# A change to a kernel

A Trainium2 kernel in Tile for eight cores. Each change is traced through the code before it is run; then its result is given, and at the end why.

## The inputs

From the reference program:

~~~python
D_MODEL = 1024
BATCH = 1
SEQ = 512
DEPTH = 2
GRID_W = 64
CTX_LEN = 256
ROPE_THETA = 10000.0
NORM_EPS = 1e-6
SUBLN_EPS = 1e-5
LN_EPS = 1e-5
Q_BLOCK = 128
A_GROUPS = 8
A_WIDTH = D_MODEL // 2
A_GROUP_DIM = A_WIDTH // A_GROUPS
A_CHUNK = 128
B_HEADS = 4
B_HEAD_DIM = 64
B_V_DIM = 2 * B_HEAD_DIM
B_WIDTH = B_HEADS * B_V_DIM
B_QK = B_HEADS * 2 * B_HEAD_DIM
EVEN_IN = 3 * A_WIDTH + 2 * B_QK + 2 * B_WIDTH
EVEN_MIX = A_WIDTH + B_WIDTH
EVEN_SPLITS = (A_WIDTH, 2 * A_WIDTH, 3 * A_WIDTH, 3 * A_WIDTH + B_QK,
               3 * A_WIDTH + 2 * B_QK, 3 * A_WIDTH + 2 * B_QK + B_WIDTH)
C_HEADS = 8
C_NOPE = 128
C_ROPE = 64
C_V = 128
C_Q_RANK = 256
C_KV_RANK = 128
C_WIDTH = C_HEADS * C_V
ODD_IN = C_Q_RANK + C_KV_RANK + C_ROPE + C_WIDTH
ODD_SPLITS = (C_Q_RANK, C_Q_RANK + C_KV_RANK, C_Q_RANK + C_KV_RANK + C_ROPE)
N_EVEN = (DEPTH + 1) // 2
N_ODD = DEPTH // 2
kernel_name = 'hybrid_gmlp_diffattn_mla_prefix_dit'
F32 = jnp.float32
~~~

The reference program's inputs, by name, type and shape, before any split over the cores:

~~~text
x: bfloat16 [1, 512, 1024]
c: bfloat16 [1, 1024]
ctx: bfloat16 [1, 256, 1024]
c_ctx: bfloat16 [1024]
norm_w: bfloat16 [2, 1024]
ada_w: bfloat16 [2, 1024, 3072]
ada_b: bfloat16 [2, 3072]
even_w_in: bfloat16 [1, 1024, 3584]
a_ws: bfloat16 [1, 8, 128, 128]
a_bs: bfloat16 [1, 8, 128]
a_ln_w: bfloat16 [1, 512]
a_ln_b: bfloat16 [1, 512]
b_lq1: bfloat16 [1, 64]
b_lk1: bfloat16 [1, 64]
b_lq2: bfloat16 [1, 64]
b_lk2: bfloat16 [1, 64]
b_subln_w: bfloat16 [1, 128]
even_w_out: bfloat16 [1, 1024, 1024]
odd_w_in: bfloat16 [1, 1024, 1472]
c_q_norm_w: bfloat16 [1, 256]
c_wq_b: bfloat16 [1, 256, 1536]
c_kv_norm_w: bfloat16 [1, 128]
c_wkv_b: bfloat16 [1, 128, 2048]
odd_w_out: bfloat16 [1, 1024, 1024]
final_w: bfloat16 [1024]
~~~

## The kernel

This version passes the check below. Parts that the changes do not touch are left out, as marked.

~~~python
import math
import numpy as np
import concourse.bass as bass
from concourse import mybir
from concourse.libnrt import PhysicalAddress, get_dma_mask_from_physical, logical_to_physical_core_id
BF = mybir.dt.bfloat16
FH = mybir.dt.float16
F32 = mybir.dt.float32
ACT = mybir.ActivationFunctionType
OP = mybir.AluOpType
AX = mybir.AxisListType
GROUPS = [list(range(8))]
CORES = ("core_a", "core_b", "hbm")
PAIRS = ("core_a", "core_b")
P = 128
LAM_INIT = 0.8 - 0.6 * math.exp(-0.3 * 0)
def input_shard_spec():
    return {
        "ada_w": (None, None, CORES),
        "ada_b": (None, CORES),
        "c_wq_b": (None, None, CORES),
        "c_wkv_b": (None, None, CORES),
        "a_ws": (None, PAIRS, None, None),
        "a_bs": (None, PAIRS, None),
        "a_ln_w": (None, PAIRS),
        "a_ln_b": (None, PAIRS),
    }
def _tables():
# ... lines 29 to 32 left out
    cols = np.arange(gw)[:, None] * inv[None, :]
    def part(fn, neg=False):
        a = np.ones((64, 8))
        b = np.ones((64, 64))
        for d in range(64):
            f = d % 16
            sg = -1.0 if (neg and (d % 32) < 16) else 1.0
            if d < 32:
                a[d] = sg * fn(rows[:, f])
            else:
                b[d] = sg * fn(cols[:, f])
        return a, b
# ... lines 45 to 81 left out
def kernel(tc, ins, outs):
# ... lines 83 to 87 left out
    E = mybir.EngineType
    def after(dma, inst):
        tc.add_manual_dep(dma.ins, inst.ins.name,
                          mybir.DependencyInfo(mybir.DependencyClass.Sync, mybir.DependencyReason.DATA),
                          reason="paced load")
    from contextlib import ExitStack
    with ExitStack() as st:
        sb = st.enter_context(tc.sbuf_pool(name="sb", bufs=1))
        wk = st.enter_context(tc.sbuf_pool(name="wk", bufs=2))
        pbig = st.enter_context(tc.psum_pool(name="pbig", bufs=2))
        pacc = st.enter_context(tc.psum_pool(name="pacc", bufs=2))
        ptr = st.enter_context(tc.psum_pool(name="ptr", bufs=1))
        pts = st.enter_context(tc.psum_pool(name="pts", bufs=1))
        st.enter_context(tc.manual_schedule(engines={E.PE, E.Activation, E.DVE, E.Pool, E.SP}))
        def big(name, shape=(P, 2, 512), dt=F32):
            return pbig.tile(list(shape), dt, name=name, tag="big")
        def acc(name, shape=(P, 512), dt=F32):
            return pacc.tile(list(shape), dt, name=name, tag="acc")
        turn = [0]
        def trp(name, shape, dt=F32):
            n = int(np.prod(shape[1:])) * mybir.dt.size(dt)
            turn[0] ^= 1
            if turn[0] or n > 1536:
                turn[0] = 1
                return ptr.tile(list(shape), dt, name=name, tag="tr")
            return pts.tile(list(shape), dt, name=name, tag="ts")
        dz = sb.tile([P, P], BF, name="dz")
        def warm(n, out):
            for _ in range(n):
                nc.tensor.matmul(out, dz[:], dz[:], start=True, stop=True)
        def tile(name, shape, dt=F32, tag=None):
            return sb.tile(list(shape), dt, name=name, tag=tag or name)
        mm = nc.tensor.matmul
        V, A, G = nc.vector, nc.scalar, nc.gpsimd
# ... lines 122 to 127 left out
        A.dma_start(out=cond[:, 0, :], in_=ins["c"][0].rearrange("(p k) -> p k", k=8))
        A.dma_start(out=cond[:, 1, :], in_=ins["c_ctx"].rearrange("(p k) -> p k", k=8))
        A.dma_start(out=cmat[:], in_=c_mat[:, 0:2 * P])
# ... lines 131 to 133 left out
        G.dma_start(out=rowsA[0:16, :], in_=ins["norm_w"].rearrange("l (b c) -> (l b) c", c=P))
        G.dma_start(out=rowsA[16:22, :], in_=ins["ada_b"].rearrange("l (b c) -> (l b) c", c=P))
# ... lines 136 to 145 left out
        SRC = {"au": 0, "av": 1, "az": 2, "q": 3, "k": 4, "bv": 5, "bz": 6}
        W = {}
        def load_seg(nm):
            W[nm] = tile("W_" + nm, [P, 8, P], BF)
            return nc.sync.dma_start(out=W[nm][:], in_=wv[:, :, SRC[nm], bass.ds(hb, 1), :].rearrange("p k h c -> p k (h c)"))
# ... lines 151 to 171 left out
        idb = tile("idb", [P, P], BF)
        def rsqrt_sum(out, ss, eps):
            G.tensor_scalar(out=out, in0=ss, scalar1=eps, scalar2=None, op0=OP.add)
            G.tensor_tensor(out=out, in0=out, in1=mhalf[0:ss.shape[0], 0:ss.shape[-1]], op=OP.pow)
# ... lines 176 to 179 left out
        A.activation(out=cth[:], in_=condf[:], func=ACT.Tanh, scale=0.5)
        V.scalar_tensor_tensor(out=condf[:], in0=cth[:], scalar=1.0, in1=condf[:], op0=OP.add, op1=OP.mult)
        sc = tile("sc", [P, 8, 2], FH)
        V.tensor_scalar(out=sc[:], in0=condf[:].rearrange("p c k -> p k c"), scalar1=0.5, scalar2=None, op0=OP.mult)
        kps = ptr.tile([P, 384], F32, name="ps_k", tag="tr")
        warm(40, kps[:, 0:P])
        def ada_mm(w, pool_tile):
            pm = pool_tile[:, 0:6].rearrange("p (a b) -> p a b", a=3)
            for j in range(3):
                for k in range(8):
                    mm(pm[:, j, :], w[:, k, j * P:(j + 1) * P], sc[:, k, :], start=(k == 0), stop=(k == 7))
            return pm
        def ada_mine(pm, layer):
            mine = tile("mine%d" % layer, [P, 3, 2])
            i = V.tensor_tensor(out=mine[:], in0=pm,
                                in1=vcA[:, 16 + 3 * layer:19 + 3 * layer].unsqueeze(2).to_broadcast([P, 3, 2]), op=OP.add)
            return mine, i
# ... lines 197 to 200 left out
        pm0 = ada_mm(ada0, pts.tile([P, 8], F32, name="pm0", tag="ts"))
# ... lines 202 to 217 left out
        def x_sq(t, eng):
            junk = wk.tile([P, 1024], BF, name="junk", tag="junk")
            if eng is A:
                A.activation(out=junk[:], in_=xt[:, t, :], func=ACT.Square, accum_out=ss0[:, t:t + 1])
            else:
                V.scalar_tensor_tensor(out=junk[:], in0=xt[:, t, :], scalar=1.0, in1=xt[:, t, :], op0=OP.mult, op1=OP.mult,
                                       accum_out=ss0[:, t:t + 1])
        def x_h(t):
            xh[t] = wk.tile([P, 1024], FH, name="xh", tag="xh", bufs=3)
            V.tensor_scalar(out=xh[t][:], in0=xt[:, t, :], scalar1=r0[:, t:t + 1], scalar2=32.0, op0=OP.mult, op1=OP.mult)
        def x_tr(t):
            for k in range(8):
                nc.tensor.transpose(xp[t][:, k, :], xh[t][:, k * P:(k + 1) * P], idh)
# ... lines 231 to 253 left out
        G.dma_start(out=rowsB[0:1, :], in_=ins["b_subln_w"][:, :])
        G.dma_start(out=rowsB[1:2, :], in_=ins["a_ln_w"][:, :])
        G.dma_start(out=bs2[:], in_=ins["a_bs"][0])
        G.dma_start(out=sel2[:], in_=c_mat[0:2, 2 * P:3 * P])
        G.dma_start(out=lnb[:], in_=ins["a_ln_b"][:, :].to_broadcast([P, P]))
# ... lines 259 to 261 left out
        V.scalar_tensor_tensor(out=s0[:], in0=m0[:, 8:16, :], scalar=1.0,
                               in1=vcA[:, 0:8].unsqueeze(2).to_broadcast([P, 8, 2]), op0=OP.add, op1=OP.mult)
# ... lines 264 to 266 left out
        krps = pts.tile([P, 256], F32, name="ps_kr", tag="ts")
        qps = acc("ps_q", (P, 384))
        kcp = big("kcp")
        def k_lat(k):
            mm(kps[:, 0:256], W["k"][:, k, :], xm[:, k, 0:256], start=(k == 0), stop=(k == 7))
        def k_ctx(k):
            mm(kcp[:, 0, 0:P], W["k"][:, k, :], xm[:, k, 256:384], start=(k == 0), stop=(k == 7))
        def k_rot(k):
            mm(krps[:], Wkr[:, k, :], xm[:, k, 0:256], start=(k == 0), stop=(k == 7))
        def q_all(k):
            mm(qps[:], W["q"][:, k, :], xm[:, k, :], start=(k == 0), stop=(k == 7))
# ... lines 278 to 293 left out
        def proj(ps, seg, ks=range(8)):
            for k in ks:
                mm(ps, W[seg][:, k, :], xm[:, k, :], start=(k == 0), stop=(k == 7))
        def rope(t1in, t2in, sn, dst):
            t1 = wk.tile([P, 256], F32, name="t1", tag="t1")
            V.tensor_tensor(out=t1[:], in0=t1in, in1=cosF, op=OP.mult)
            t2 = wk.tile([P, 256], F32, name="t2", tag="t2")
            V.tensor_tensor(out=t2[:], in0=t2in(), in1=sn, op=OP.mult)
            return V.tensor_tensor(out=dst[:, 0:256], in0=t1[:], in1=t2[:], op=OP.add)
# ... lines 303 to 319 left out
        def send_cols(buf, t):
            return buf[:, 4 * t:4 * t + 4, 0:32] if t < 2 else buf[:, :, 32:48]
        def tok_cols(ap, t):
            return ap.rearrange("p (s j) -> p s j", j=32 if t < 2 else 16)
        sm, es, S0, Ot = {}, {}, {}, {}
        def at_s(t, hfs=(0, 1), ms_=(0, 1)):
            if t not in S0:
                S0[t] = [big("S"), big("S")]
            for m in ms_:
                for hf in hfs:
                    ql = qT[64 * m:64 * m + 64, t * P:(t + 1) * P]
                    lo, hi = (0, 384) if t < 2 else (256, 384)
                    mm(S0[t][m][:, hf, 0:hi - lo], ql, kT[hf][64 * m:64 * m + 64, lo:hi], start=True, stop=True)
        nm8s = {}
        def at_s2():
            S = big("S", (P, 2, 4, P))
            for m in range(2):
                for hf in range(2):
                    mm(S[:, m, hf, :], qT[64 * m:64 * m + 64, 256:384], kT[hf][64 * m:64 * m + 64, 256:384], start=True, stop=True)
            S0[2] = [S[:, m, 0:2, :] for m in range(2)]
            S0["c"] = S
        def at_max2():
            nm = wk.tile([P, 2], F32, name="nm2", tag="nm2")
            V.reduce_max(out=nm[:], in_=S0["c"][:, :, 0:2, :].rearrange("p m h k -> p m (h k)"), axis=AX.X, negate=True)
            nm8 = wk.tile([P, 2], F32, name="nm28", tag="nm28")
            V.tensor_scalar(out=nm8[:], in0=nm[:], scalar1=0.125, scalar2=None, op0=OP.mult)
            for m in range(2):
                nm8s[2, m] = nm8[:, m:m + 1]
        def at_max(t, m):
            n = 384 if t < 2 else 128
            nm = wk.tile([P, 1], F32, name="nm", tag="nm", bufs=4)
            V.reduce_max(out=nm[:], in_=S0[t][m][:, :, 0:n], axis=AX.XY, negate=True)
            nm8 = wk.tile([P, 1], F32, name="nm8", tag="nm8", bufs=4)
            V.tensor_scalar(out=nm8[:], in0=nm[:], scalar1=0.125, scalar2=None, op0=OP.mult)
            nm8s[t, m] = nm8[:]
        def at_exp(t, m):
            n = 384 if t < 2 else 128
            if m == 0:
                sm[t] = wk.tile([P, 2], F32, name="sm", tag="sm")
            e = wk.tile([P, 2, 384], FH, name="e%d" % m, tag="e%d" % m)
            A.activation(out=e[:, :, 0:n], in_=S0[t][m][:, :, 0:n], func=ACT.Exp, scale=0.125, bias=nm8s[t, m],
                         accum_out=sm[t][:, m:m + 1])
            es[t, m] = e
        D0 = {}
        rcs = {}
        def at_rc(t):
            rcs[t] = wk.tile([P, 2], F32, name="rc", tag="rc")
            V.reciprocal(rcs[t][:], sm[t][:])
        def at_diag(t):
            if t not in rcs:
                at_rc(t)
            rc = rcs[t]
            D = wk.tile([P, 2, P], BF, name="D", tag="D")
            V.tensor_scalar(out=D[:, 0, :], in0=idb[:], scalar1=rc[:, 0:1], scalar2=None, op0=OP.mult)
            V.tensor_scalar(out=D[:, 1, :], in0=idb[:], scalar1=rc[:, 1:2], scalar2=nlam[:], op0=OP.mult, op1=OP.mult)
            D0[t] = D
        pTs = {}
        def at_tr(t, ev=(None, None)):
            pTs[t] = wk.tile([P, 2, 3, P], BF, name="pT", tag="pT")
# ... lines 379 to 389 left out
        def at_ev(t, tps0, hf, eng):
            hn = 3 if t < 2 else 1
            if t == 2:
                A.copy(pTs[t][:, :, 0, :], tps0[2][:])
            elif eng is A:
                A.copy(pTs[t][:, hf, 0:hn, :], tps0[hf][:, 0:hn, :])
            else:
                V.tensor_copy(pTs[t][:, hf, 0:hn, :], tps0[hf][:, 0:hn, :])
        def at_o(t, O):
            n = 3 if t < 2 else 1
            for hf in range(2):
                for i in range(n):
                    mm(O[:], pTs[t][:, hf, i, :], Vt[hf][:, i if t < 2 else 2, :], start=(hf == 0 and i == 0), stop=(hf == 1 and i == n - 1))
            Ot[t] = O
        def osq(t):
            so = wk.tile([P, 1], F32, name="so", tag="so")
            j2 = wk.tile([P, P], F32, name="j2", tag="j2")
            A.activation(out=j2[:], in_=Ot[t][:], func=ACT.Square, accum_out=so[:])
            ro = wk.tile([P, 1], F32, name="ro", tag="ro")
            rsqrt_sum(ro[:], so[:], 128e-5)
            return ro
        def o_on(t, ro):
            on = wk.tile([P, P], FH, name="on", tag="on")
            A.activation(out=on[:], in_=Ot[t][:], func=ACT.Copy, scale=ro[:])
            return on
        def o_tr(t, on):
            op_ = acc("onT", (P, P), FH)
            nc.tensor.transpose(op_[:], on[:], idh)
            return op_
        def o_send(t, op_):
            return V.scalar_tensor_tensor(out=send_cols(sendB, t), in0=tok_cols(op_[:], t), scalar=wsub[:],
                                          in1=tok_cols(zg[:, t * P:(t + 1) * P], t), op0=OP.mult, op1=OP.mult)
        def expand(name, src, dt=F32, eng=G):
            t = tile(name, [P, 8, 2, 48], dt)
            for f in range(2):
                eng.tensor_copy(t[:, :, f, 0:32], src[:, :, 0:1].to_broadcast([P, 8, 32]))
                eng.tensor_copy(t[:, :, f, 32:48], src[:, :, 1:2].to_broadcast([P, 8, 16]))
            return t[:].rearrange("p k f j -> p k (f j)")
        def pair_send(cc, sem, dst, src):
            for arm in tc.SwitchCoreId([E.Pool], n=256):
                rank = arm.logical % 8
                pa = PhysicalAddress.from_phys(logical_to_physical_core_id(arm.logical - rank + (rank ^ 1), arm.node_id_4), node_id=arm.node_id_4)
                cc.remote_dma(dst, src, remote_sem=sem, pid=pa.pnc, routing_id=pa.rid,
                              dma_engine_mask=get_dma_mask_from_physical(arm.pa.phys, pa.phys))
# ... lines 434 to 439 left out
        W1 = tile("W1", [P, 8, 448], BF)
        w1v = ins["odd_w_in"][0].rearrange("(k p) c -> p k c", p=P)
        with tc.collective(replica_groups=GROUPS, shared_outs=[kT[1][:], Vt[1][:], stall[:], ev1[:], rec[:]], sems=5) as cc:
# ... lines 443 to 449 left out
            pre = wk.tile([P, 256], FH, name="pre", tag="pre")
# ... lines 451 to 465 left out
            ps_au = pts.tile([P, 384], F32, name="ps_au", tag="ts")
# ... lines 467 to 470 left out
            for t in range(3):
                j2 = wk.tile([P, P], F32, name="j2", tag="j2")
# ... lines 473 to 477 left out
            ps_v = ptr.tile([P, 3, P], F32, name="ps_v", tag="tr")
# ... lines 479 to 485 left out
            for i in range(4):
                d = nc.sync.dma_start(out=Wo[i // 2][:, 2 * (i % 2):2 * (i % 2) + 2, :], in_=wov[:, 2 * i:2 * i + 2, :])
                if i == 0:
                    after(d, gate_w)
                    nc.sync.dma_start(out=rowsC[0:2, :], in_=ins["c_q_norm_w"][0].rearrange("(b c) -> b c", c=P))
                    nc.sync.dma_start(out=rowsC[2:3, :], in_=ins["c_kv_norm_w"][:, :])
                    nc.sync.dma_start(out=rowsC[3:11, :], in_=ins["final_w"].rearrange("(b c) -> b c", c=P))
                if i == 2:
                    nc.sync.dma_start(out=cm2[:], in_=c_mat[:, 2 * P:5 * P])
                    for f in range(2):
                        nc.sync.dma_start(out=xown[48 * f:48 * f + 32, :], in_=xo_l[bass.ds(pid, 1), f, :, :].rearrange("s j d -> (s j) d"))
                        nc.sync.dma_start(out=xown[48 * f + 32:48 * f + 48, :], in_=xo_c[bass.ds(pid, 1), f, :, :].rearrange("s j d -> (s j) d"))
            nc.sync.dma_start(out=ckr[:].rearrange("p a b -> p (a b)"), in_=c_kr[bass.ds(pid, 1), :, :].rearrange("s p c -> p (s c)"))
            gate_v = V.tensor_copy(Vt[0][:], ps_v[:])
            pair_send(cc, rv, Vt[1][:], Vt[0][:])
            ps_az = pts.tile([P, 384], F32, name="ps_az", tag="ts")
            proj(ps_az[:], "az", range(0, 3))
            at_s(1, ms_=(0,))
            wsT = tile("wsT", [P, 2, P], BF)
            tp = acc("wstp", (P, 2, P), BF)
            for g in range(2):
                nc.tensor.transpose(tp[:, g, :], aws[:, g, :], idb[:])
            vr = ptr.tile([P, 2], BF, name="vrB", tag="tr")
# ... lines 509 to 513 left out
            cps = ptr.tile([P, P], F32, name="cps", tag="tr")
# ... lines 515 to 534 left out
            tza = wk.tile([P, 384], F32, name="tz", tag="tz")
# ... lines 536 to 568 left out
            def vn_t(t, eng):
                eng.tensor_scalar(out=vn[:, t, :], in0=gv[:, t, :], scalar1=mom[:, 0, t:t + 1], scalar2=rln[:, t:t + 1],
                                  op0=OP.subtract, op1=OP.mult)
# ... lines 572 to 578 left out
            V.tensor_tensor(out=uz[:], in0=uz[:], in1=gu[:], op=OP.mult)
            proj(ps_bz, "bz", range(3, 4))
            at_o(0, ptr.tile([P, P], F32, name="O", tag="tr"))
            ro0 = osq(0)
            mx = pts.tile([P, 3, P], F32, name="mx", tag="ts")
            for g in range(2):
                for t in range(3):
                    mm(mx[64 * g:64 * g + 64, t, :], vn[:, t, 64 * g:64 * g + 64], wsT[:, g, :], start=True, stop=True)
            tp2 = at_tr(2)
            at_ev(2, tp2, 0, A)
            proj(ps_bz, "bz", range(4, 6))
            Ob = big("O", (P, P))
            at_o(1, Ob)
            ro1 = osq(1)
            Oc = acc("O", (P, P))
            at_o(2, Oc)
            ro2 = osq(2)
            proj(ps_bz, "bz", range(6, 8))
            tz = wk.tile([P, 384], F32, name="tz", tag="tz")
            A.activation(out=tz[:], in_=ps_bz, func=ACT.Tanh, scale=0.5)
            on0 = o_on(0, ro0)
            ta = tile("ta", [P, 3, P], FH)
            V.scalar_tensor_tensor(out=ta[:], in0=mx[:], scalar=wln[:], in1=Cm[:].unsqueeze(1).to_broadcast([P, 3, P]),
                                   op0=OP.mult, op1=OP.add)
            zg = tile("zg", [P, 384])
            V.tensor_tensor(out=sendA[:, :, 0:32], in0=ta[:, 0:2, :].rearrange("p t (s j) -> p (t s) j", j=32),
                            in1=uz[:, 0:256].rearrange("p (s j) -> p s j", j=32), op=OP.mult)
            V.tensor_tensor(out=send_cols(sendA, 2), in0=tok_cols(ta[:, 2, :], 2), in1=tok_cols(uz[:, 256:384], 2), op=OP.mult)
            V.scalar_tensor_tensor(out=zg[:], in0=tz[:], scalar=1.0, in1=ps_bz, op0=OP.add, op1=OP.mult)
            wz = big("wz", (P, P))
            onT0 = o_tr(0, on0)
            on1 = o_on(1, ro1)
            o_send(0, onT0)
            warm(3, wz[:])
            onT1 = o_tr(1, on1)
            warm(5, wz[:])
            on2 = o_on(2, ro2)
            o_send(1, onT1)
            onT2 = o_tr(2, on2)
            gate_b = o_send(2, onT2)
            iab = cc.remote_dma_broadcast_einops(rec[:].rearrange("p r a j -> p r (a j)"), send[:].rearrange("p s a j -> p s (a j)"),
                                                 remote_sem=rab, rearrange="R p S f -> S p R f")
            m1 = ev1[:].rearrange("p r j c -> p (r j) c")
            xop = ptr.tile([P, 8, 96], BF, name="xop", tag="tr")
# ... lines 623 to 626 left out
            vr = pts.tile([P, 11], BF, name="vrC", tag="ts")
# ... lines 628 to 632 left out
            V.scalar_tensor_tensor(out=s1[:], in0=m1[:, 8:16, :], scalar=1.0,
                                   in1=vcA[:, 8:16].unsqueeze(2).to_broadcast([P, 8, 2]), op0=OP.add, op1=OP.mult)
            t1h = tile("t1h", [P, 8, 2], FH)
            V.tensor_copy(t1h[:], m1[:, 0:8, :])
            s1e = expand("s1e", s1[:], FH, eng=V)
            cc.wait_inc(rab, iab, acquire=[rec[:]])
        d = nc.sync.dma_start(out=W1[:, 0:4, :], in_=w1v[:, 0:4, 0:448])
        after(d, gate_b)
        nc.sync.dma_start(out=W1[:, 4:8, :], in_=w1v[:, 4:8, 0:448])
        wkv = tile("wkv", [P, 256], BF)
        nc.sync.dma_start(out=wkv[:], in_=ins["c_wkv_b"][0])
        wq = tile("wq", [P, 2, 192], BF)
        nc.sync.dma_start(out=wq[:], in_=ins["c_wq_b"][0].rearrange("(k p) c -> p k c", p=P))
        W1z = tile("W1z", [P, 8, 1024], BF)
        for i in range(3):
            nc.sync.dma_start(out=W1z[:, 3 * i:min(8, 3 * i + 3), :], in_=w1v[:, 3 * i:min(8, 3 * i + 3), 448:1472])
        Hq = [acc("H0", (P, 2, 96)), acc("H1", (P, 2, 96)), big("H2", (P, 2, 96)), big("H3", (P, 2, 96))]
        rv_ = rec[:].rearrange("p (h f) a j -> p h f a j", f=2)
        rA, rB = rv_[:, :, :, 0, :], rv_[:, :, :, 1, :]
        warm(14, Hq[3][:].rearrange("p a b -> p (a b)")[:, 0:P])
        for b in range(8):
            for h in range(4):
                mm(Hq[b // 2][:, b % 2, :].rearrange("p (f j) -> p f j", f=2), Wo[0][:, h, b * P:(b + 1) * P], rA[:, h, :, :], start=(b % 2 == 0 and h == 0), stop=False,
                   skip_group_check=True)
        dn = ptr.tile([P, 4, 2], F32, name="dn", tag="tr")
        h1 = tile("h1", [P, 8, 96], FH)
        hsq = tile("hsq", [P, 8, 96], BF)
        ms = pts.tile([P, 96], F32, name="ms", tag="ts")
        for q in range(4):
            for b in (2 * q, 2 * q + 1):
                for h in range(4):
                    mm(Hq[q][:, b % 2, :].rearrange("p (f j) -> p f j", f=2), Wo[1][:, h, b * P:(b + 1) * P], rB[:, h, :, :], start=False, stop=(h == 3), skip_group_check=True)
        def down(dn, k, mv, first, last):
            for i, (w, n) in enumerate([(W1[:, k, 256:384], P), (W1[:, k, 0:128], P), (W1[:, k, 128:256], P), (W1[:, k, 320:448], P)]):
                mm(dn[0:n, i, :], w, mv, start=(first and i == 0), stop=last, skip_group_check=True)
        for k in range(8):
            down(dn, k, t1h[:, k, :], k == 0, k == 7)
        h1s = tile("h1s", [P, 8, 96], FH)
        dm = acc("dm", (P, 4, 96))
        SL = [slice(2 * q, 2 * q + 2) for q in range(4)]
        def h1_m(q):
            V.tensor_tensor(out=h1[:, SL[q], :], in0=Hq[q][:], in1=g0e[:, SL[q], :], op=OP.mult)
        def h1_a(q, eng):
            eng.tensor_tensor(out=h1[:, SL[q], :], in0=h1[:, SL[q], :], in1=xoT[:, SL[q], :], op=OP.add)
            A.activation(out=hsq[:, SL[q], :], in_=h1[:, SL[q], :], func=ACT.Square)
        def h1_s(q):
            V.tensor_tensor(out=h1s[:, SL[q], :], in0=h1[:, SL[q], :], in1=s1e[:, SL[q], :], op=OP.mult)
# ... lines 680 to 691 left out
        for q in range(4):
            for k in (2 * q, 2 * q + 1):
                mm(ms[:], ones[:], hsq[:, k, :], start=(k == 0), stop=(k == 7))
            for k in (2 * q, 2 * q + 1):
                down(dm, k, h1s[:, k, :], k == 0, k == 7)
        dsh = tile("dsh", [P, 4, 2])
        A.copy(dsh[:], dn[:])
        dse = tile("dse", [P, 4, 2, 48], FH)
        for f in range(2):
            for c, lo, hi in ((0, 0, 32), (1, 32, 48)):
                G.tensor_copy(dse[:, :, f, lo:hi], dsh[:, :, c:c + 1].to_broadcast([P, 4, hi - lo]))
        kp = big("kp")
        warm(20, kp[:, 0, 0:P])
        lnv = tile("lnv", [P, 96])
        A.activation(out=lnv[:], in_=ms[:], func=ACT.Ln, scale=1.0 / 1024, bias=eps6[:])
        rs = tile("rs", [P, 96])
        A.activation(out=rs[:], in_=lnv[:], func=ACT.Exp, scale=-0.5)
        tab = tile("tab", [P, 4, 2, 2, 32])
        for f in range(2):
# ... lines 711 to 722 left out
        def dn_mul(i0, i1):
            V.tensor_tensor(out=dnf[:, i0:i1, :], in0=dm[:, i0:i1, :], in1=rs[:].unsqueeze(1).to_broadcast([P, i1 - i0, 96]), op=OP.mult)
        dn_mul(0, 3)
        V.tensor_tensor(out=dnf[:, 0:3, :], in0=dnf[:, 0:3, :], in1=dsef[:, 0:3, :], op=OP.add)
        dsq = tile("dsq", [P, 3, 96], BF)
        A.activation(out=dsq[:], in_=dnf[:, 0:3, :], func=ACT.Square)
        dn_mul(3, 4)
        V.tensor_tensor(out=krh[:], in0=dnf[:, 3, :], in1=dsef[:, 3, :], op=OP.add)
        msd = pts.tile([P, 2, 96], F32, name="msd", tag="ts")
# ... lines 732 to 738 left out
        A.activation(out=lnd[:], in_=msd[:], func=ACT.Ln, scale=1.0 / 128, bias=eps6[:])
        rd = tile("rd", [P, 2, 96])
        A.activation(out=rd[:], in_=lnd[:], func=ACT.Exp, scale=-0.5)
# ... lines 742 to 745 left out
        V.tensor_tensor(out=x1z[:], in0=h1s[:].rearrange("p k (f j) -> p k f j", f=2)[:, :, :, 0:32],
                        in1=rs[:].rearrange("p (f j) -> p f j", f=2)[:, :, 0:32].unsqueeze(1).to_broadcast([P, 8, 2, 32]), op=OP.mult)
        V.tensor_tensor(out=k1t[:], in0=krp[:], in1=ckr[:], op=OP.mult)
        V.tensor_tensor(out=skv[:, 1, :], in0=k1t[:, 0, :], in1=k1t[:, 1, :], op=OP.add)
        V.scalar_tensor_tensor(out=skv[:, 0, :], in0=dnf[:, 0, :], scalar=vcB[:, 4:5], in1=rd[:, 0, :], op0=OP.mult, op1=OP.mult)
# ... lines 751 to 754 left out
        V.tensor_tensor(out=x1z[:], in0=x1z[:],
                        in1=t1h[:, :, 0:1].unsqueeze(3).to_broadcast([P, 8, 2, 32]), op=OP.add)
# ... lines 757 to 763 left out
        KV = tile("KV", [P, 2, 8, 96], FH)
        CQ = tile("CQ", [P, 2, 8, 64], FH)
# ... lines 766 to 771 left out
        zs = tile("zs", [P, 8, 64], BF)
        def z_part(q, pool_tile):
            for b in range(4):
                for k in range(8):
                    mm(pool_tile[:, b, :], W1z[:, k, (4 * q + b) * P:(4 * q + b + 1) * P], x1z[:, k].rearrange("p f j -> p (f j)"),
                       start=(k == 0), stop=(k == 7))
            return pool_tile
        def z_gate(q, z):
            tz1 = wk.tile([P, 4, 64], F32, name="tz1", tag="tz1")
            A.activation(out=tz1[:], in_=z[:], func=ACT.Tanh, scale=0.5)
            return lambda: V.scalar_tensor_tensor(out=zs[:, 4 * q:4 * q + 4, :], in0=tz1[:], scalar=1.0, in1=z[:], op0=OP.add, op1=OP.mult)
        warm(22, kp[:, 0, 0:P])
        z0 = z_part(0, ptr.tile([P, 4, 64], F32, name="Za", tag="tr"))
        z_mul0 = z_gate(0, z0)
        ckvT = KV[:, 0, :, :].rearrange("p r c -> p (r c)")
        krT = KV[:, 1, :, :].rearrange("p r c -> p (r c)")
        cqT = [CQ[:, k, :, :].rearrange("p r c -> p (r c)") for k in range(2)]
        kn = [tile("kn0", [P, 384], FH), tile("kn1", [P, 384], FH)]
        qn = [tile("qn0", [P, P], FH), tile("qn1", [P, 384], FH)]
        qr = [tile("qr0", [P, P], FH), tile("qr1", [P, 384], FH)]
        tabf = tab[:].rearrange("p s u f j -> p (s u f j)")
        for j in range(2):
            mm(kp[:, j, 0:384], wkv[:, 0:P], ckvT[:, 384 * j:384 * j + 384], start=True, stop=True)
        plo = pts.tile([P, 2, P], F32, name="ps_lo", tag="ts")
        pq = acc("ps_qn", (P, 384))
        pr = acc("ps_qr", (P, 384))
        for w, lo_, hi_ in ((wq[:, :, 0:P], plo[:, 0, :], None), (wqr[:], plo[:, 1, :], None), (wq[:, :, 0:P], None, pq), (wqr[:], None, pr)):
            for k in range(2):
                if lo_ is not None:
                    mm(lo_, w[:, k, :], cqT[k][:, 0:P], start=(k == 0), stop=(k == 1))
                else:
                    mm(hi_[:], w[:, k, :], cqT[k][:, P:512], start=(k == 0), stop=(k == 1))
        vp = [ptr.tile([P, 3, P], F32, name="vp0", tag="tr"), pts.tile([P, 3, P], F32, name="vp1", tag="ts")]
        V1 = tile("V1", [P, 6, P], FH)
        A.copy(kn[0][:], kp[:, 0, 0:384])
        V.tensor_copy(kn[1][:], kp[:, 1, 0:384])
        A.copy(qn[0][:], plo[:, 0, :])
        V.tensor_tensor(out=qr[0][:], in0=plo[:, 1, :], in1=tabf[:, 0:P], op=OP.mult)
        z_mul0()
        isq = (128 + 64) ** -0.5
        sO = tile("sO", [P, 8, 64], BF)
        rO = tile("rO", [P, 8, 64], BF)
        S1, e1, sm1 = {}, {}, {}
        def l1_s(t):
            S1[t] = big("S1")
            a, o = min(t, 1), max(t - 1, 0) * P
            for j in range(2):
                mm(S1[t][:, j, 0:384], qn[a][:, o:o + P], kn[j][:], start=True, stop=False)
                mm(S1[t][:, j, 0:384], qr[a][:, o:o + P], krT[:, 384 * j:384 * j + 384], start=False, stop=True)
        nm1 = {}
        def l1_max(t):
            nm = wk.tile([P, 1], F32, name="nm", tag="nm", bufs=4)
            V.reduce_max(out=nm[:], in_=S1[t][:, :, 0:384], axis=AX.XY, negate=True)
            nm8 = wk.tile([P, 1], F32, name="nm8", tag="nm8", bufs=4)
            V.tensor_scalar(out=nm8[:], in0=nm[:], scalar1=isq, scalar2=None, op0=OP.mult)
            nm1[t] = nm8
        def l1_exp(t):
            e = wk.tile([P, 2, 384], FH, name="e0", tag="e0")
            sm1[t] = wk.tile([P, 1], F32, name="sm1", tag="sm1")
            A.activation(out=e[:], in_=S1[t][:, :, 0:384], func=ACT.Exp, scale=isq, bias=nm1[t][:], accum_out=sm1[t][:])
            e1[t] = e
        D1, p1 = {}, {}
        def l1_diag(t):
            rc = wk.tile([P, 1], F32, name="rc1", tag="rc1")
            V.reciprocal(rc[:], sm1[t][:])
            D1[t] = wk.tile([P, P], FH, name="D1", tag="D1")
            V.tensor_scalar(out=D1[t][:], in0=idh, scalar1=rc[:], scalar2=None, op0=OP.mult)
        tps = {}
        def l1_tr(t):
            if t == 2:
                tb = big("pTb")
                tps[t] = [tb[:, hf, 0:384].rearrange("p (a b) -> p a b", a=3) for hf in range(2)]
            else:
                tps[t] = [acc("pTp", (P, 3, P))[:], acc("pTp", (P, 3, P))[:]]
            p1[t] = wk.tile([P, 2, 3, P], FH, name="p1", tag="p1")
            for hf in range(2):
                for i in range(3):
                    mm(tps[t][hf][:, i, :], e1[t][:, hf, i * P:(i + 1) * P], D1[t][:], start=True, stop=True)
        def l1_ev(t, hf, eng):
            if eng is A:
                A.copy(p1[t][:, hf], tps[t][hf])
            else:
                V.tensor_copy(p1[t][:, hf], tps[t][hf])
        def l1_o(t):
            O = ptr.tile([P, P], F32, name="O1", tag="tr")
            for j in range(6):
                mm(O[:], V1[:, j, :], p1[t][:, j // 3, j % 3, :], start=(j == 0), stop=(j == 5))
            A.copy(sO[:, 2 * t:2 * t + 2, :].rearrange("p s j -> p (s j)"), O[:])
        fall = [tile("fall0", [64, 8, 512], BF, "WoA"), tile("fall1", [64, 8, 512], BF, "WoB")]
        for q in range(2):
            G.memset(fall[q][:], 0.0)
        l1_s(0)
        A.copy(qn[1][:], pq[:])
        V.tensor_tensor(out=qr[1][:], in0=pr[:], in1=tabf[:, P:512], op=OP.mult)
        l1_max(0)
        for q in range(2):
            for j in range(3):
                mm(vp[q][:, j, :], ckvT[:, (3 * q + j) * P:(3 * q + j + 1) * P], wkv[:, P:2 * P], start=True, stop=True)
        A.copy(V1[:, 0:3, :], vp[0][:])
        A.copy(V1[:, 3:6, :], vp[1][:])
        l1_s(1)
        l1_exp(0)
        l1_max(1)
        l1_exp(1)
        l1_diag(0)
        l1_s(2)
        l1_tr(0)
        l1_max(2)
        l1_s(3)
        l1_ev(0, 0, A)
        l1_ev(0, 1, A)
        l1_exp(2)
        l1_o(0)
        l1_diag(1)
        l1_tr(1)
        l1_max(3)
        l1_ev(1, 0, A)
        l1_exp(3)
        l1_diag(2)
        l1_ev(1, 1, V)
        l1_tr(2)
        l1_ev(2, 0, A)
        z1 = z_part(1, pts.tile([P, 4, 64], F32, name="Zb", tag="ts"))
        l1_o(1)
        l1_ev(2, 1, V)
        l1_diag(3)
        l1_tr(3)
        l1_ev(3, 0, A)
        l1_ev(3, 1, V)
        l1_o(2)
        l1_o(3)
        z_gate(1, z1)()
        A.preload_act_table_set("natural_log_exp_and_others")
        with tc.collective(replica_groups=GROUPS, shared_outs=[rO[:]], sems=1) as cc:
            (r,) = cc.sems
            inc = cc.remote_dma_broadcast_einops(rO[:], sO[:], remote_sem=r, rearrange="R p S f -> S p R f")
            H2 = [acc("H2a", (P, 2, 64)), acc("H2b", (P, 2, 64)), ptr.tile([P, 2, 64], F32, name="H2c", tag="tr"),
                  pts.tile([P, 2, 64], F32, name="H2d", tag="ts")]
            warm(16, H2[0][:].rearrange("p a b -> p (a b)")[:, 0:P])
            cc.wait_inc(r, inc, acquire=[rO[:]])
        og = tile("og", [P, 8, 64], BF)
        for q in range(2):
# ... lines 914 to 918 left out
        h2sq = tile("h2sq", [P, 8, 64], BF)
        fT = [big("fT0", (P, 512), BF), big("fT1", (P, 512), BF)]
        for hh in range(2):
            for b in range(8):
# ... lines 923 to 925 left out
        def h2_m(q):
            sl = slice(2 * q, 2 * q + 2)
            V.tensor_tensor(out=h2[:, sl, :], in0=H2[q][:], in1=m1[:, 16 + 2 * q:18 + 2 * q, 0:1].to_broadcast([P, 2, 64]), op=OP.mult)
        def h2_a(q):
            sl = slice(2 * q, 2 * q + 2)
            V.tensor_tensor(out=h2[:, sl, :].rearrange("p k (f j) -> p k f j", f=2), in0=h2[:, sl, :].rearrange("p k (f j) -> p k f j", f=2),
                            in1=h1l[:, sl, :, 0:32], op=OP.add)
            A.activation(out=h2sq[:, sl, :], in_=h2[:, sl, :], func=ACT.Square)
        def h2_w(q, eng):
            for b in (2 * q, 2 * q + 1):
                if eng is A:
                    A.activation(out=hf_[:, b, :], in_=h2[:, b, :], func=ACT.Copy, scale=vcB[:, 5 + b:6 + b])
                else:
                    eng.tensor_scalar(out=hf_[:, b, :], in0=h2[:, b, :], scalar1=vcB[:, 5 + b:6 + b], scalar2=None, op0=OP.mult)
        def h2_tr(q):
            for b in (2 * q, 2 * q + 1):
                nc.tensor.transpose(fT[b // 4][0:64, (b % 4) * P:(b % 4 + 1) * P], hf_[:, b, :], idb[:])
# ... lines 943 to 953 left out
        h2_w(3, V)
        ss2p = acc("ss2p", (P, P))
        warm(14, ss2p[:])
        for q in range(3):
            h2_tr(q)
        for b in range(8):
            mm(ss2p[0:64, 0:1], h2sq[:, b, :], ones[:, 0:1], start=(b == 0), stop=(b == 7))
        h2_tr(3)
        ln2 = tile("ln2", [64, 1])
        A.activation(out=ln2[:], in_=ss2p[0:64, 0:1], func=ACT.Ln, scale=1.0 / 1024, bias=eps6[0:64, :])
        r2 = tile("r2", [64, 1])
        A.activation(out=r2[:], in_=ln2[:], func=ACT.Exp, scale=-0.5)
        foh = [tile("fo0", [64, 512], BF), tile("fo1", [64, 512], BF)]
        for q in range(2):
            A.activation(out=foh[q][:, 0:256], in_=fT[q][0:64, 0:256], func=ACT.Copy, scale=r2[:])
            V.tensor_scalar(out=foh[q][:, 256:512], in0=fT[q][0:64, 256:512], scalar1=r2[:], scalar2=None, op0=OP.mult)
        ov = outs[0][0].rearrange("(f s j) d -> f j s d", f=2, s=8)
        for q in range(2):
            nc.sync.dma_start(out=ov[0, :, 0, 512 * q:512 * q + 512], in_=foh[q][0:32, :])
            A.dma_start(out=ov[1, :, 0, 512 * q:512 * q + 512], in_=foh[q][32:64, :])
        with tc.collective(replica_groups=GROUPS, shared_outs=[fall[0][:], fall[1][:]], sems=2) as cc:
            total = 0
            for src in range(1, 8):
                total += bin(get_dma_mask_from_physical(logical_to_physical_core_id(src, 0), logical_to_physical_core_id(0, 0))).count("1")
            for q in range(2):
                for arm in tc.SwitchCoreId([E.Pool], n=256):
# ... lines 980 to 984 left out
                    else:
                        if q == 0:
                            cc.wait_entry_barrier(synchronizes=[fall[0][:], fall[1][:]])
                        cc.wait_inc(cc.sems[q], total, acquire=[fall[q][:]])
                for f in range(2):
                    A.dma_start(out=ov[f, :, 1:8, 512 * q:512 * q + 512], in_=fall[q][32 * f:32 * f + 32, 1:8, :]) if f else \
                        nc.sync.dma_start(out=ov[f, :, 1:8, 512 * q:512 * q + 512], in_=fall[q][32 * f:32 * f + 32, 1:8, :])
~~~

## The check

Each version is built for the chip and then run in the instruction-level simulator with its race detector on. The run must end, and the outputs must be finite and agree with the reference within bounds. A version can fail by a data race, a semaphore race, a deadlock, NaN or inf, wrong values, a read of memory that it has not written, or a refusal by the build. The simulator fills memory that was never written with NaN and refuses most reads of bytes that still belong to an earlier tile. Tile gives a tile its slot at its first write; tiles of one tag take their slots in the order in which the code first writes them, while other ready work may be reordered; a deadlock over slots is found when the kernel is built.

## Change 1, to the kernel above

~~~diff
--- before.py
+++ after.py
@@ -401,16 +401,17 @@
                 for i in range(n):
                     mm(O[:], pTs[t][:, hf, i, :], Vt[hf][:, i if t < 2 else 2, :], start=(hf == 0 and i == 0), stop=(hf == 1 and i == n - 1))
             Ot[t] = O
-        def osq(t):
-            so = wk.tile([P, 1], F32, name="so", tag="so")
+        def osq(t, so):
             j2 = wk.tile([P, P], F32, name="j2", tag="j2")
-            A.activation(out=j2[:], in_=Ot[t][:], func=ACT.Square, accum_out=so[:])
-            ro = wk.tile([P, 1], F32, name="ro", tag="ro")
-            rsqrt_sum(ro[:], so[:], 128e-5)
+            A.activation(out=j2[:], in_=Ot[t][:], func=ACT.Square, accum_out=so)
+        def oro(so):
+            ro = wk.tile([P, 2], F32, name="ro", tag="ro")
+            n = so.shape[-1]
+            rsqrt_sum(ro[:, 0:n], so, 128e-5)
             return ro
         def o_on(t, ro):
             on = wk.tile([P, P], FH, name="on", tag="on")
-            A.activation(out=on[:], in_=Ot[t][:], func=ACT.Copy, scale=ro[:])
+            A.activation(out=on[:], in_=Ot[t][:], func=ACT.Copy, scale=ro)
             return on
         def o_tr(t, on):
             op_ = acc("onT", (P, P), FH)
@@ -495,6 +496,7 @@
                     for f in range(2):
                         nc.sync.dma_start(out=xown[48 * f:48 * f + 32, :], in_=xo_l[bass.ds(pid, 1), f, :, :].rearrange("s j d -> (s j) d"))
                         nc.sync.dma_start(out=xown[48 * f + 32:48 * f + 48, :], in_=xo_c[bass.ds(pid, 1), f, :, :].rearrange("s j d -> (s j) d"))
+            nc.sync.dma_start(out=W1[:, 0:4, :], in_=w1v[:, 0:4, 0:448])
             nc.sync.dma_start(out=ckr[:].rearrange("p a b -> p (a b)"), in_=c_kr[bass.ds(pid, 1), :, :].rearrange("s p c -> p (s c)"))
             gate_v = V.tensor_copy(Vt[0][:], ps_v[:])
             pair_send(cc, rv, Vt[1][:], Vt[0][:])
@@ -579,7 +581,9 @@
             V.tensor_tensor(out=uz[:], in0=uz[:], in1=gu[:], op=OP.mult)
             proj(ps_bz, "bz", range(3, 4))
             at_o(0, ptr.tile([P, P], F32, name="O", tag="tr"))
-            ro0 = osq(0)
+            so0 = wk.tile([P, 1], F32, name="so0", tag="so0")
+            osq(0, so0[:])
+            ro0 = oro(so0[:])
             mx = pts.tile([P, 3, P], F32, name="mx", tag="ts")
             for g in range(2):
                 for t in range(3):
@@ -589,14 +593,16 @@
             proj(ps_bz, "bz", range(4, 6))
             Ob = big("O", (P, P))
             at_o(1, Ob)
-            ro1 = osq(1)
+            so1 = wk.tile([P, 2], F32, name="so1", tag="so1")
+            osq(1, so1[:, 0:1])
             Oc = acc("O", (P, P))
             at_o(2, Oc)
-            ro2 = osq(2)
+            osq(2, so1[:, 1:2])
+            ro1 = oro(so1[:])
             proj(ps_bz, "bz", range(6, 8))
             tz = wk.tile([P, 384], F32, name="tz", tag="tz")
             A.activation(out=tz[:], in_=ps_bz, func=ACT.Tanh, scale=0.5)
-            on0 = o_on(0, ro0)
+            on0 = o_on(0, ro0[:, 0:1])
             ta = tile("ta", [P, 3, P], FH)
             V.scalar_tensor_tensor(out=ta[:], in0=mx[:], scalar=wln[:], in1=Cm[:].unsqueeze(1).to_broadcast([P, 3, P]),
                                    op0=OP.mult, op1=OP.add)
@@ -605,14 +611,14 @@
                             in1=uz[:, 0:256].rearrange("p (s j) -> p s j", j=32), op=OP.mult)
             V.tensor_tensor(out=send_cols(sendA, 2), in0=tok_cols(ta[:, 2, :], 2), in1=tok_cols(uz[:, 256:384], 2), op=OP.mult)
             V.scalar_tensor_tensor(out=zg[:], in0=tz[:], scalar=1.0, in1=ps_bz, op0=OP.add, op1=OP.mult)
-            wz = big("wz", (P, P))
+            wz = pts.tile([P, P], F32, name="wz", tag="ts")
+            warm(13, wz[:])
             onT0 = o_tr(0, on0)
-            on1 = o_on(1, ro1)
+            on1 = o_on(1, ro1[:, 0:1])
             o_send(0, onT0)
-            warm(3, wz[:])
+            on2 = o_on(2, ro1[:, 1:2])
+            warm(6, wz[:])
             onT1 = o_tr(1, on1)
-            warm(5, wz[:])
-            on2 = o_on(2, ro2)
             o_send(1, onT1)
             onT2 = o_tr(2, on2)
             gate_b = o_send(2, onT2)
@@ -636,9 +642,8 @@
             V.tensor_copy(t1h[:], m1[:, 0:8, :])
             s1e = expand("s1e", s1[:], FH, eng=V)
             cc.wait_inc(rab, iab, acquire=[rec[:]])
-        d = nc.sync.dma_start(out=W1[:, 0:4, :], in_=w1v[:, 0:4, 0:448])
+        d = nc.sync.dma_start(out=W1[:, 4:8, :], in_=w1v[:, 4:8, 0:448])
         after(d, gate_b)
-        nc.sync.dma_start(out=W1[:, 4:8, :], in_=w1v[:, 4:8, 0:448])
         wkv = tile("wkv", [P, 256], BF)
         nc.sync.dma_start(out=wkv[:], in_=ins["c_wkv_b"][0])
         wq = tile("wq", [P, 2, 192], BF)
@@ -649,12 +654,18 @@
         Hq = [acc("H0", (P, 2, 96)), acc("H1", (P, 2, 96)), big("H2", (P, 2, 96)), big("H3", (P, 2, 96))]
         rv_ = rec[:].rearrange("p (h f) a j -> p h f a j", f=2)
         rA, rB = rv_[:, :, :, 0, :], rv_[:, :, :, 1, :]
-        warm(14, Hq[3][:].rearrange("p a b -> p (a b)")[:, 0:P])
+        def down(dn, k, mv, first, last):
+            for i, (w, n) in enumerate([(W1[:, k, 256:384], P), (W1[:, k, 0:128], P), (W1[:, k, 128:256], P), (W1[:, k, 320:448], P)]):
+                mm(dn[0:n, i, :], w, mv, start=(first and i == 0), stop=last, skip_group_check=True)
+        warm(4, Hq[3][:].rearrange("p a b -> p (a b)")[:, 0:P])
+        dn = ptr.tile([P, 4, 2], F32, name="dn", tag="tr")
+        for k in range(4):
+            down(dn, k, t1h[:, k, :], k == 0, False)
+            warm(2, Hq[3][:].rearrange("p a b -> p (a b)")[:, 0:P])
         for b in range(8):
             for h in range(4):
                 mm(Hq[b // 2][:, b % 2, :].rearrange("p (f j) -> p f j", f=2), Wo[0][:, h, b * P:(b + 1) * P], rA[:, h, :, :], start=(b % 2 == 0 and h == 0), stop=False,
                    skip_group_check=True)
-        dn = ptr.tile([P, 4, 2], F32, name="dn", tag="tr")
         h1 = tile("h1", [P, 8, 96], FH)
         hsq = tile("hsq", [P, 8, 96], BF)
         ms = pts.tile([P, 96], F32, name="ms", tag="ts")
@@ -662,11 +673,8 @@
             for b in (2 * q, 2 * q + 1):
                 for h in range(4):
                     mm(Hq[q][:, b % 2, :].rearrange("p (f j) -> p f j", f=2), Wo[1][:, h, b * P:(b + 1) * P], rB[:, h, :, :], start=False, stop=(h == 3), skip_group_check=True)
-        def down(dn, k, mv, first, last):
-            for i, (w, n) in enumerate([(W1[:, k, 256:384], P), (W1[:, k, 0:128], P), (W1[:, k, 128:256], P), (W1[:, k, 320:448], P)]):
-                mm(dn[0:n, i, :], w, mv, start=(first and i == 0), stop=last, skip_group_check=True)
-        for k in range(8):
-            down(dn, k, t1h[:, k, :], k == 0, k == 7)
+        for k in range(4, 8):
+            down(dn, k, t1h[:, k, :], False, k == 7)
         h1s = tile("h1s", [P, 8, 96], FH)
         dm = acc("dm", (P, 4, 96))
         SL = [slice(2 * q, 2 * q + 2) for q in range(4)]
@@ -700,8 +708,8 @@
         for f in range(2):
             for c, lo, hi in ((0, 0, 32), (1, 32, 48)):
                 G.tensor_copy(dse[:, :, f, lo:hi], dsh[:, :, c:c + 1].to_broadcast([P, 4, hi - lo]))
-        kp = big("kp")
-        warm(20, kp[:, 0, 0:P])
+        kp = [big("kp0"), big("kp1")]
+        warm(20, kp[0][:, 0, 0:P])
         lnv = tile("lnv", [P, 96])
         A.activation(out=lnv[:], in_=ms[:], func=ACT.Ln, scale=1.0 / 1024, bias=eps6[:])
         rs = tile("rs", [P, 96])
@@ -780,7 +788,7 @@
             tz1 = wk.tile([P, 4, 64], F32, name="tz1", tag="tz1")
             A.activation(out=tz1[:], in_=z[:], func=ACT.Tanh, scale=0.5)
             return lambda: V.scalar_tensor_tensor(out=zs[:, 4 * q:4 * q + 4, :], in0=tz1[:], scalar=1.0, in1=z[:], op0=OP.add, op1=OP.mult)
-        warm(22, kp[:, 0, 0:P])
+        warm(22, kp[0][:, 0, 0:P])
         z0 = z_part(0, ptr.tile([P, 4, 64], F32, name="Za", tag="tr"))
         z_mul0 = z_gate(0, z0)
         ckvT = KV[:, 0, :, :].rearrange("p r c -> p (r c)")
@@ -791,7 +799,7 @@
         qr = [tile("qr0", [P, P], FH), tile("qr1", [P, 384], FH)]
         tabf = tab[:].rearrange("p s u f j -> p (s u f j)")
         for j in range(2):
-            mm(kp[:, j, 0:384], wkv[:, 0:P], ckvT[:, 384 * j:384 * j + 384], start=True, stop=True)
+            mm(kp[j][:, 0, 0:384], wkv[:, 0:P], ckvT[:, 384 * j:384 * j + 384], start=True, stop=True)
         plo = pts.tile([P, 2, P], F32, name="ps_lo", tag="ts")
         pq = acc("ps_qn", (P, 384))
         pr = acc("ps_qr", (P, 384))
@@ -801,13 +809,12 @@
                     mm(lo_, w[:, k, :], cqT[k][:, 0:P], start=(k == 0), stop=(k == 1))
                 else:
                     mm(hi_[:], w[:, k, :], cqT[k][:, P:512], start=(k == 0), stop=(k == 1))
-        vp = [ptr.tile([P, 3, P], F32, name="vp0", tag="tr"), pts.tile([P, 3, P], F32, name="vp1", tag="ts")]
+        vp = [acc("vp0", (P, 3, P)), pts.tile([P, 3, P], F32, name="vp1", tag="ts")]
         V1 = tile("V1", [P, 6, P], FH)
-        A.copy(kn[0][:], kp[:, 0, 0:384])
-        V.tensor_copy(kn[1][:], kp[:, 1, 0:384])
+        A.copy(kn[0][:], kp[0][:, 0, 0:384])
+        V.tensor_copy(kn[1][:], kp[1][:, 0, 0:384])
         A.copy(qn[0][:], plo[:, 0, :])
         V.tensor_tensor(out=qr[0][:], in0=plo[:, 1, :], in1=tabf[:, 0:P], op=OP.mult)
-        z_mul0()
         isq = (128 + 64) ** -0.5
         sO = tile("sO", [P, 8, 64], BF)
         rO = tile("rO", [P, 8, 64], BF)
@@ -859,47 +866,48 @@
             A.copy(sO[:, 2 * t:2 * t + 2, :].rearrange("p s j -> p (s j)"), O[:])
         fall = [tile("fall0", [64, 8, 512], BF, "WoA"), tile("fall1", [64, 8, 512], BF, "WoB")]
         for q in range(2):
-            G.memset(fall[q][:], 0.0)
+            G.memset(fall[q][:, 0, 0:1], 0.0)
         l1_s(0)
         A.copy(qn[1][:], pq[:])
         V.tensor_tensor(out=qr[1][:], in0=pr[:], in1=tabf[:, P:512], op=OP.mult)
         l1_max(0)
+        l1_s(1)
         for q in range(2):
             for j in range(3):
                 mm(vp[q][:, j, :], ckvT[:, (3 * q + j) * P:(3 * q + j + 1) * P], wkv[:, P:2 * P], start=True, stop=True)
-        A.copy(V1[:, 0:3, :], vp[0][:])
-        A.copy(V1[:, 3:6, :], vp[1][:])
-        l1_s(1)
         l1_exp(0)
         l1_max(1)
+        V.tensor_copy(V1[:, 0:3, :], vp[0][:])
         l1_exp(1)
         l1_diag(0)
+        z_mul0()
         l1_s(2)
         l1_tr(0)
+        A.copy(V1[:, 3:6, :], vp[1][:])
+        l1_ev(0, 0, A)
+        l1_ev(0, 1, A)
         l1_max(2)
         l1_s(3)
-        l1_ev(0, 0, A)
-        l1_ev(0, 1, A)
-        l1_exp(2)
-        l1_o(0)
         l1_diag(1)
         l1_tr(1)
+        l1_exp(2)
         l1_max(3)
-        l1_ev(1, 0, A)
+        l1_o(0)
         l1_exp(3)
+        l1_ev(1, 0, V)
         l1_diag(2)
-        l1_ev(1, 1, V)
         l1_tr(2)
+        l1_ev(1, 1, A)
+        l1_diag(3)
+        l1_o(1)
         l1_ev(2, 0, A)
-        z1 = z_part(1, pts.tile([P, 4, 64], F32, name="Zb", tag="ts"))
-        l1_o(1)
         l1_ev(2, 1, V)
-        l1_diag(3)
         l1_tr(3)
+        l1_o(2)
         l1_ev(3, 0, A)
         l1_ev(3, 1, V)
-        l1_o(2)
         l1_o(3)
+        z1 = z_part(1, big("Zb", (P, 4, 64)))
         z_gate(1, z1)()
         A.preload_act_table_set("natural_log_exp_and_others")
         with tc.collective(replica_groups=GROUPS, shared_outs=[rO[:]], sems=1) as cc:
@@ -907,7 +915,7 @@
             inc = cc.remote_dma_broadcast_einops(rO[:], sO[:], remote_sem=r, rearrange="R p S f -> S p R f")
             H2 = [acc("H2a", (P, 2, 64)), acc("H2b", (P, 2, 64)), ptr.tile([P, 2, 64], F32, name="H2c", tag="tr"),
                   pts.tile([P, 2, 64], F32, name="H2d", tag="ts")]
-            warm(16, H2[0][:].rearrange("p a b -> p (a b)")[:, 0:P])
+            warm(2, H2[0][:].rearrange("p a b -> p (a b)")[:, 0:P])
             cc.wait_inc(r, inc, acquire=[rO[:]])
         og = tile("og", [P, 8, 64], BF)
         for q in range(2):
@@ -954,19 +962,19 @@
         h2_w(3, V)
         ss2p = acc("ss2p", (P, P))
         warm(14, ss2p[:])
-        for q in range(3):
+        for q in range(2):
             h2_tr(q)
         for b in range(8):
             mm(ss2p[0:64, 0:1], h2sq[:, b, :], ones[:, 0:1], start=(b == 0), stop=(b == 7))
+        h2_tr(2)
         h2_tr(3)
         ln2 = tile("ln2", [64, 1])
         A.activation(out=ln2[:], in_=ss2p[0:64, 0:1], func=ACT.Ln, scale=1.0 / 1024, bias=eps6[0:64, :])
         r2 = tile("r2", [64, 1])
         A.activation(out=r2[:], in_=ln2[:], func=ACT.Exp, scale=-0.5)
         foh = [tile("fo0", [64, 512], BF), tile("fo1", [64, 512], BF)]
-        for q in range(2):
-            A.activation(out=foh[q][:, 0:256], in_=fT[q][0:64, 0:256], func=ACT.Copy, scale=r2[:])
-            V.tensor_scalar(out=foh[q][:, 256:512], in0=fT[q][0:64, 256:512], scalar1=r2[:], scalar2=None, op0=OP.mult)
+        V.tensor_scalar(out=foh[0][:], in0=fT[0][0:64, :], scalar1=r2[:], scalar2=None, op0=OP.mult)
+        A.activation(out=foh[1][:], in_=fT[1][0:64, :], func=ACT.Copy, scale=r2[:])
         ov = outs[0][0].rearrange("(f s j) d -> f j s d", f=2, s=8)
         for q in range(2):
             nc.sync.dma_start(out=ov[0, :, 0, 512 * q:512 * q + 512], in_=foh[q][0:32, :])
~~~

### Trace

1. The diff, in order:
 - `osq`/`oro`/`o_on`: `so0` [P,1], `so1` [P,2], `ro` [P,2], all in wk.
 - W1[:,0:4] load moves ahead of `gate_v`; W1[:,4:8] alone is paced by `gate_b`.
 - `wz` moves from tag big to ts; warm counts and `on2` move.
 - `down` is defined earlier; k=0..3 of `dn` (tag tr) run before the Hq matmuls.
 - `kp` becomes two big tiles.
 - `vp0` moves from tr to acc; `z_mul0` moves later.
 - `G.memset(fall[q][:], 0.0)` becomes `G.memset(fall[q][:, 0, 0:1], 0.0)`.
 - The l1 sequence is reordered; `z1` moves from ts to big.
 - Fewer warms before H2; `h2_tr(2)` follows the ss2p sums; `foh` is split by tile.

2. Norm scalars. `osq(1, so1[:, 0:1])` and `osq(2, so1[:, 1:2])` write both columns before `oro(so1[:])` reads them on Pool. `ro[:, 0:n]` has n=1 for `ro0` and n=2 for `ro1`; `o_on` reads columns 0, then 0 and 1, all written. Does mhalf have two columns? Its allocation is left out; `rsqrt_sum` slices it by `ss.shape[-1]`, so the helper is written for several widths, but the width itself is unseen. Tag ro now carries two tiles on two slots.

3. `wz` in ts. The previous ts tile, `mx`, is last read by the V op writing `ta`, earlier in code. `warm(13, wz[:])` waits for it, and that V op needs nothing later from PE. The next ts tile, `vrC`, follows `warm(6)`. Tag on has two slots: `on2` needs `on0`, whose reader `o_tr(0)` is already issued. Tag acc holds Oc and onT0; onT1 needs one of them free, by `on2` or `o_send(0)`, both ahead of `o_tr(1)`. No cycle.

4. W1 and `dn`. W1 has its own tag and is declared before the collective, so the early load targets fresh bytes. `down` at k=0 uses W1[:,0]; k=4 uses the paced half; each matmul depends on its DMA. The `t1h` copy precedes in code.
 For `dn`, k=0,i=0 has start=True; the other i at k=0 find clear bits and overwrite; k=1..7 add, with the last call stopping at k=7. The Trainium skill's PSUM page says a first matmul clears bits over its whole 2 KiB bank, so the intervening `warm(2, Hq[3]...)` matters only if it shares the bank. Hq[3] is in a big slot and `dn` in tr, so the sums survive. Hq[3] restarts at b=6,h=0, after all warms; b=7 then overwrites on clear bits. `xop`, the previous tr tile, has its evacuation in left-out lines before this point.

5. `kp` in two tiles. `kp[0]` and `kp[1]` use both big slots (2 banks each, 4 banks) after H2 and H3 have been read. `A.copy(kn[0])` and `V.tensor_copy(kn[1])` free them before `l1_s(0)` and `l1_s(1)` on PE. The first 384 columns are 1536 bytes, inside one bank.

6. The l1 order by slots.
 - big: S1[0], S1[1]; S1[2] needs exp0; S1[3] needs exp1; pTb needs exp2, ahead of `l1_tr(2)`; Zb needs exp3 or the pTb evacuation, both earlier.
 - acc: pq and pr are read by the copies to qn[1], qr[1]; vp0 then takes a slot and is read by V after `l1_max(1)`; pTp(0) follows; pTp(1) needs ev(0,0) and ev(0,1), ahead of `l1_tr(1)`; pTp(3) needs ev(1,0) and ev(1,1), both ahead.
 - tr: Za is freed by `z_mul0`, after diag0 and before `l1_o(0)`; each later O1 needs the previous A copy into sO.
 - e0: exp2 needs tr0, exp3 needs tr1, both earlier. D1: diag2 needs tr0, diag3 needs tr1. p1: ev(2,0) needs o0, ev(3,0) needs o1. sm1: exp2 needs diag0, exp3 needs diag1.
 Every wait points backwards in code, so deadlock is ruled out here. V1[:,3:6] is copied on A before `l1_o(0)` reads it.

7. The tail. H2d in ts needs only vp1's copy. fT0 and fT1 take big slots after pTb and Zb. `h2_tr(2)` and `h2_tr(3)` write fT[1] before `foh[1]` reads it; `h2_tr(0)` and `h2_tr(1)` fill all of fT[0]. Both `foh` tiles are written in full [64,512] before the DMAs and sends.

8. `fall`. Each tile is [64,8,512] bf16, 8192 bytes per partition, on tag WoA or WoB. Wo is indexed `[:, h, b*P:...]` for h=0..3 and b=0..7: 4×1024 bf16, also 8192 bytes. Wo's allocation is left out; the explicit tags WoA/WoB indicate that slot is reused. The new memset writes one element, bytes 0..1, on 64 partitions. Slices 1..7, bytes 1024..8191, are not written by it.
 Who writes them before the read? On the collecting core, the senders: `for src in range(1, 8)` totals the increments and `cc.wait_inc(cc.sems[q], total, acquire=[fall[q][:]])` stands in the `else` arm. There the old bytes are replaced, and the memset touches none of the slices 1:8.

9. Do the other cores read those slices? The `for f in range(2):` loop with `in_=fall[q][32 * f:32 * f + 32, 1:8, :]` is indented beside `for arm`, inside `for q`, outside every switch arm. So all eight cores issue these four DMAs. The sender arm, lines 980 to 984, is left out; yet the total is formed for destination core 0 from sources 1 to 7, and only the else arm waits. On a core such as rank 3, the printed lines show no local write and no wait on an arrival for fall[:,1:8]. Before the change the full memset gave it zeros there. Now bytes 1024..8191 hold Wo's content, or nothing written if the slot were fresh. Either is a read that the simulator refuses or fills with NaN. Could the shared_outs declaration count as a write? It names the destination; no printed line moves data into these cores' fall.

10. Forecast. The norm scalars, PSUM slots, accumulation bits and l1 order close. The remaining fault is step 9: senders store fall slices that the shrunken memset no longer writes, on every schedule. A read of bytes left from an earlier tile is expected first. The uncertainty lies in the hidden sender lines and in how byte ownership passes when a slot is claimed by one element.

Verdict before the run: it reads memory that it has not written, or goes out of bounds (chance of passing: 36 in 100).

### Result

The version read memory that it had not written, or went out of bounds.

~~~text
concourse.bass_interp.WorkerFailure: Worker process crashed during simulation: 4 (exit code 1), 7 (exit code 1), 8 (exit code 1)
Worker 4 raised RuntimeError: Attempt to read data for sbuf tensor fall0_1727 (id: 176) accessed memory that's potentially conflicting with
- WoA_436 (line 119, id: 68)
(The other workers' errors are in this exception's `raised`, and on stderr.)
~~~

## Trying a fix

Step 9 found it. The refused read of `fall0_1727` is its output load of slices 1:8, and `WoA_436` is the earlier tile whose bytes the one-element memset left there. Restoring the full memset supplies those 7 slices on every core; the same line covers `fall1`.

~~~diff
--- before.py
+++ after.py
@@ -867,5 +867,5 @@
         fall = [tile("fall0", [64, 8, 512], BF, "WoA"), tile("fall1", [64, 8, 512], BF, "WoB")]
         for q in range(2):
-            G.memset(fall[q][:, 0, 0:1], 0.0)
+            G.memset(fall[q][:], 0.0)
         l1_s(0)
         A.copy(qn[1][:], pq[:])
~~~

All 8192 bytes per partition of both tiles are written before the four loads, on collecting and sending cores alike, as in the passing kernel. The memset needs no new space and waits only on the last uses of Wo, which lie earlier. The remaining risk is a second fault, hidden so far, in the reordered PSUM slots or the early `W1` load; the trace finds no cycle there, so it weighs little. Chance of passing: 88 in 100.

The patched version passed the check.

The pass confirms that full writes of both tiles remove the refusal; the patched version was not run on a chip. The patch cures the fault and gives up the shortened memset. A memset of slices `1:8` would likely do, untested. The "output load" and "four loads" are stores to `ov`, and the message names no instruction. "waits only on the last uses of Wo" is false: `manual_schedule` includes `E.Pool`, so earlier Pool work precedes it too.

## Why change 1 failed

The deciding rule, that most reads of bytes that still belong to an earlier tile are refused, comes from the check's text. Before the change the full memset protected the store on every core: a core that receives nothing stored zeros. On a chip the stale bytes would be read without complaint; whether they spoil the answer depends on whether those cores' output rows are used, which is not printed.

The trace in hindsight. The forecast was right, and step 9 decided it. Step 8's byte counts recount correctly: 8×512×2 = 8192, and slice 1 starts at 1024. Step 9's "only the else arm waits" is false: as called here, `cc.wait_inc` declares a coming count and itself executes nothing. The DMA after the join is what waits, and on the other cores the join pads the count, so that wait brings no data into `fall`. Step 7's "fill all of fT[0]" is too wide: the transposes write partitions 0 to 63, which are all that is read. The first run settles that declaring `fall` in `shared_outs` did not make all of `fall0` readable on worker 4. The width of mhalf in step 2, `xop`'s evacuation in step 4 and the sender arm in step 9 rested on left-out lines; the patched version shares all three and passes.

To carry over. When a memset of a tile is shrunk, check on every core, not only the receiving one, that each byte of the tile read later, inside or outside the switch arms, still has a writer ahead of the read.
